# MLP start: accumulating-DMA residuals for the first weight splits, and a reordered second up-projection unit

A Trainium2 kernel in Tile, reviewed for correctness before it was run.

## The reference

~~~python
import math
import jax, jax.numpy as jnp
from jax import lax
import numpy as np
D_MODEL = 1024
BATCH = 1
SEQ = 512
DEPTH = 2
DEC_BATCH = 1
DEC_SEQ = 256
PAST_LEN = 128
N_MIXERS = 2
N_ATTN_LAYERS = (DEPTH + 1) // 2
N_CONV_LAYERS = DEPTH // 2
HEAD_DIM = 64
N_HEADS = D_MODEL // HEAD_DIM
N_KV_HEADS = N_HEADS // 4
Q_PER_KV = N_HEADS // N_KV_HEADS
WINDOW = 128
BLOCK = 128
N_BUCKETS = 32
MAX_DISTANCE = 128
CONV_WIDTH = 3
D_FF = 4 * D_MODEL
PLE_DIM = 256
EPS = 1e-6
NEG_INF = -1e30
kernel_name = "hybrid_swa_shortconv_encoder"
def rms_norm(x, g):
    xf = x.astype(jnp.float32)
    y = xf * lax.rsqrt(jnp.mean(xf * xf, axis=-1, keepdims=True) + EPS)
    return (y * g.astype(jnp.float32)).astype(x.dtype)
def t5_bucket(rel):
    half = N_BUCKETS // 2
    max_exact = half // 2
    ret = jnp.where(rel > 0, half, 0)
    n = jnp.abs(rel)
    nf = jnp.maximum(n, 1).astype(jnp.float32)
    large = max_exact + (jnp.log(nf / max_exact) / math.log(MAX_DISTANCE / max_exact)
                         * (half - max_exact)).astype(jnp.int32)
    large = jnp.minimum(large, half - 1)
    return ret + jnp.where(n < max_exact, n, large)
def band_geometry(rel_bias):
    rel = (jnp.arange(3 * BLOCK)[None, :] - BLOCK) - jnp.arange(BLOCK)[:, None]
    in_window = jnp.abs(rel) <= WINDOW
    bias = rel_bias[t5_bucket(rel)].astype(jnp.float32)
    bias = jnp.transpose(bias, (2, 0, 1)).reshape(N_KV_HEADS, Q_PER_KV, BLOCK, 3 * BLOCK)
    return bias, in_window
def window_attention(h, w_qkv, w_o, sink, band_bias, in_window):
    b, s, _ = h.shape
    nb = s // BLOCK
    qkv = h @ w_qkv
    nq = N_HEADS * HEAD_DIM
    nk = N_KV_HEADS * HEAD_DIM
    q = qkv[..., :nq].reshape(b, nb, BLOCK, N_KV_HEADS, Q_PER_KV, HEAD_DIM)
    k = qkv[..., nq:nq + nk].reshape(b, s, N_KV_HEADS, HEAD_DIM)
    v = qkv[..., nq + nk:].reshape(b, s, N_KV_HEADS, HEAD_DIM)
    pad = ((0, 0), (BLOCK, BLOCK), (0, 0), (0, 0))
    kp = jnp.pad(k, pad)
    vp = jnp.pad(v, pad)
    sink_logit = sink.astype(jnp.float32).reshape(1, N_KV_HEADS, Q_PER_KV, 1, 1)
    scale = HEAD_DIM ** -0.5
    def block_fn(n):
        qb = lax.dynamic_index_in_dim(q, n, axis=1, keepdims=False)
        kb = lax.dynamic_slice_in_dim(kp, n * BLOCK, 3 * BLOCK, axis=1)
        vb = lax.dynamic_slice_in_dim(vp, n * BLOCK, 3 * BLOCK, axis=1)
        key_pos = n * BLOCK - BLOCK + jnp.arange(3 * BLOCK)
        valid = in_window & ((key_pos >= 0) & (key_pos < s))[None, :]
        logits = jnp.einsum('bqgrd,bkgd->bgrqk', qb, kb,
                            preferred_element_type=jnp.float32) * scale + band_bias
        logits = jnp.where(valid, logits, NEG_INF)
        m = jnp.maximum(jnp.max(logits, axis=-1, keepdims=True), sink_logit)
        pexp = jnp.exp(logits - m)
        denom = jnp.sum(pexp, axis=-1, keepdims=True) + jnp.exp(sink_logit - m)
        probs = (pexp / denom).astype(vb.dtype)
        return jnp.einsum('bgrqk,bkgd->bqgrd', probs, vb)
    out = lax.map(block_fn, jnp.arange(nb))
    out = jnp.moveaxis(out, 0, 1).reshape(b, s, nq)
    return out @ w_o
def short_conv(h, w_in, conv_w, w_out):
    s = h.shape[1]
    b_gate, c_gate, u = jnp.split(h @ w_in, 3, axis=-1)
    z = c_gate * u
    half = CONV_WIDTH // 2
    zp = jnp.pad(z, ((0, 0), (half, half), (0, 0)))
    conv = zp[:, 0:s] * conv_w[0]
    for t in range(1, CONV_WIDTH):
        conv = conv + zp[:, t:t + s] * conv_w[t]
    return (b_gate * conv) @ w_out
def trunk(x, p, rel_bias, attn_w_qkv, attn_w_o, attn_sink, conv_w_in, conv_w, conv_w_out,
          mlp_w_up, mlp_w_down, ple_w_gate, ple_w_proj, norm_mix, norm_mlp, norm_ple, final_norm):
    band_bias, in_window = band_geometry(rel_bias)
    for i in range(DEPTH):
        j = i // N_MIXERS
        h = rms_norm(x, norm_mix[i])
        if i % N_MIXERS == 0:
            x = x + window_attention(h, attn_w_qkv[j], attn_w_o[j], attn_sink[j], band_bias, in_window)
        else:
            x = x + short_conv(h, conv_w_in[j], conv_w[j], conv_w_out[j])
        h = rms_norm(x, norm_mlp[i])
        x = x + jnp.square(jax.nn.relu(h @ mlp_w_up[i])) @ mlp_w_down[i]
        gate = jax.nn.sigmoid(rms_norm(x, norm_ple[i]) @ ple_w_gate[i])
        x = x + (p[i] @ ple_w_proj[i]) * gate
    return rms_norm(x, final_norm)
def setup_inputs(seed: int = 0) -> dict:
    key = jax.random.key(seed)
    ks = jax.random.split(key, 20)
    f32 = jnp.float32
    D = D_MODEL
    qkv_w = (N_HEADS + 2 * N_KV_HEADS) * HEAD_DIM
    def nrm(k, shape, scale):
        return jax.random.normal(k, shape, f32) * scale
    return {
        "x_prompt": nrm(ks[0], (BATCH, SEQ, D), 1.0),
        "x_sample": nrm(ks[1], (DEC_BATCH, DEC_SEQ, D), 1.0),
        "p_prompt": nrm(ks[2], (DEPTH, BATCH, SEQ, PLE_DIM), 1.0),
        "p_sample": nrm(ks[3], (DEPTH, DEC_BATCH, DEC_SEQ, PLE_DIM), 1.0),
        "rel_bias": nrm(ks[4], (N_BUCKETS, N_HEADS), 0.3),
        "attn_w_qkv": nrm(ks[5], (N_ATTN_LAYERS, D, qkv_w), D ** -0.5),
        "attn_w_o": nrm(ks[6], (N_ATTN_LAYERS, N_HEADS * HEAD_DIM, D), (N_HEADS * HEAD_DIM) ** -0.5),
        "attn_sink": nrm(ks[7], (N_ATTN_LAYERS, N_HEADS), 0.5),
        "conv_w_in": nrm(ks[8], (N_CONV_LAYERS, D, 3 * D), D ** -0.5),
        "conv_w": nrm(ks[9], (N_CONV_LAYERS, CONV_WIDTH, D), CONV_WIDTH ** -0.5),
        "conv_w_out": nrm(ks[10], (N_CONV_LAYERS, D, D), D ** -0.5),
        "mlp_w_up": nrm(ks[11], (DEPTH, D, D_FF), D ** -0.5),
        "mlp_w_down": nrm(ks[12], (DEPTH, D_FF, D), D_FF ** -0.5),
        "ple_w_gate": nrm(ks[13], (DEPTH, D, D), D ** -0.5),
        "ple_w_proj": nrm(ks[14], (DEPTH, PLE_DIM, D), PLE_DIM ** -0.5),
        "norm_mix": 1.0 + nrm(ks[15], (DEPTH, D), 0.05),
        "norm_mlp": 1.0 + nrm(ks[16], (DEPTH, D), 0.05),
        "norm_ple": 1.0 + nrm(ks[17], (DEPTH, D), 0.05),
        "final_norm": 1.0 + nrm(ks[18], (D,), 0.05),
    }
def reference(x_prompt, x_sample, p_prompt, p_sample, rel_bias, attn_w_qkv, attn_w_o, attn_sink,
              conv_w_in, conv_w, conv_w_out, mlp_w_up, mlp_w_down, ple_w_gate, ple_w_proj,
              norm_mix, norm_mlp, norm_ple, final_norm):
    y_prompt = trunk(x_prompt, p_prompt, rel_bias, attn_w_qkv, attn_w_o, attn_sink, conv_w_in, conv_w,
                     conv_w_out, mlp_w_up, mlp_w_down, ple_w_gate, ple_w_proj,
                     norm_mix, norm_mlp, norm_ple, final_norm)
    y_sample = trunk(x_sample, p_sample, rel_bias, attn_w_qkv, attn_w_o, attn_sink, conv_w_in, conv_w,
                     conv_w_out, mlp_w_up, mlp_w_down, ple_w_gate, ple_w_proj,
                     norm_mix, norm_mlp, norm_ple, final_norm)
    return (y_prompt, y_sample)
_drawn_inputs = setup_inputs
def setup_inputs(seed=0):
    import zlib
    import numpy as np
    out = dict(_drawn_inputs(seed))
    spreads = {}
    factors = {'attn_sink': 54.835, 'norm_ple': 6.243}
    for name, (base, spread) in spreads.items():
        noise = np.random.default_rng([zlib.crc32(name.encode()), seed]).standard_normal(out[name].shape)
        drawn = base * np.exp(spread * noise) if base else spread * noise
        out[name] = __import__('jax').numpy.asarray(drawn.astype(out[name].dtype))
    for name, factor in factors.items():
        out[name] = (out[name] * factor).astype(out[name].dtype)
    return out
~~~

## The kernel before

This version passed the check below.

Parts that the change does not touch are left out, as marked.

~~~python
import itertools
from contextlib import ExitStack
import numpy as np
import concourse.bass as bass
import concourse.tile as tile
from concourse import mybir
from concourse._compat import with_exitstack
from concourse.masks import make_identity
F32 = mybir.dt.float32
F32R = mybir.dt.float32r
AF = mybir.ActivationFunctionType
ALU = mybir.AluOpType
PSUM = bass.MemoryType.PSUM
DRAM = bass.MemoryType.DRAM
P = 128
D = 1024
KB = D // P
SEQS = (512, 256)
T = sum(SEQS)
HEADS, KV, HD = 16, 4, 64
REP = HEADS // KV
FF = 4096
EPS = 1e-6
NEG = -1e30
CH = 1024
BM, BS, BO, BT, BL = 1, 3, 1, 2, 5
NA = 1
FG = 4
NG = FF // (FG * P)
H = T // 2
SKEW = 511
ROWS = 32
EXP_LN = "natural_log_exp_and_others"
BACC = dict(dynamic_dma_scratch_size=512)
@with_exitstack
def trunk_kernel(ctx: ExitStack, tc: tile.TileContext, a: dict, out: bass.AP):
    nc = tc.nc
    act, dve, pe = nc.scalar, nc.vector, nc.tensor
    const = ctx.enter_context(tc.tile_pool(name="const", bufs=1))
    main = ctx.enter_context(tc.tile_pool(name="main", bufs=1))
    slots = ctx.enter_context(tc.tile_pool(name="slots", bufs=1))
    wp = ctx.enter_context(tc.tile_pool(name="wp", bufs=2))
    stat = ctx.enter_context(tc.tile_pool(name="stat", bufs=1))
    dram = ctx.enter_context(tc.tile_pool(name="dram", bufs=1, space=DRAM))
    act.preload_act_table_set(EXP_LN)
    tmp, turn, shift = None, 0, 0
    vec = const.tile([P, 7 * KB + 3 * KB], F32, name="vec")
# ... lines 48 to 51 left out
    sink = const.tile([P, HEADS], F32, name="sink")
    ident = const.tile([P, P], F32, name="ident")
    make_identity(nc, ident[:])
    ones32 = const.tile([P, P], F32, name="ones32")
    dve.memset(ones32[:], 1.0)
    ones = const.tile([P, P], F32R, name="ones")
    dve.tensor_copy(ones[:], ones32[:])
    eps = const.tile([P, 1], F32, name="eps")
    dve.memset(eps[:], EPS)
    def split(hi, lo, src):
        first = act.activation(hi, src, AF.Copy)
        dve.tensor_tensor(lo, src, hi.bitcast(F32), ALU.subtract)
        return first.ins
    def fetch(src):
        raw = wp.tile([P, CH], F32, name="wraw", bufs=3)
        nc.sync.dma_start(raw[:, : src.shape[1]], src)
        return raw
    def weight(src, n, raw=None, tag="w"):
# ... lines 70 to 73 left out
        hi, lo = (pool.tile([P, CH], F32R, tag=f"{tag}{p}", name=f"{tag}{p}", bufs=bufs) for p in ("hi", "lo"))
        split(hi[:, :m], lo[:, :m], raw[:, :m])
        return blocks(hi[:, :m], n), blocks(lo[:, :m], n)
    BANKS = {"A": 4, "C": 2, "B": 2}
    def bank(tag, name):
        return psum.tile([P, 512], F32, tag=tag, name=name, bufs=BANKS[tag])
# ... lines 80 to 89 left out
    def group2(ps, terms, first=True, last=True):
        n = len(terms)
        for i, (wh, wl, xh, xl) in enumerate(terms):
            for j, (w, x) in enumerate(((wh, xh), (wh, xl), (wl, xh))):
                for t, o, e in pieces(ps):
                    pe.matmul(t, lhsT=w, rhs=x[:, o:e], start=first and i == 0 and j == 0, stop=last and i == n - 1 and j == 2)
    def group(ps, terms, tokens=T):
        n = len(terms)
        for i, (wh, wl, xh, xl) in enumerate(terms):
# ... lines 99 to 109 left out
    def slot(i, name, dt=F32R, n=T):
        return (slots if i < 32 else more).tile([P, n], dt, tag=f"S{i}", name=name)
    def big(name, dt=F32):
        nonlocal turn
        if more is None:
            return tmp.tile([P, T], dt, tag="t", name=name)
        turn += 1
        return tmp.tile([P, T], dt, tag=f"q{turn % 6}", name=name, bufs=1)
# ... lines 118 to 124 left out
    class Norm:
# ... lines 126 to 145 left out
        def temp(self, name, dt=F32):
            if more is not None:
                return big(name, dt)[:, : self.n]
            return tmp.tile([P, T], dt, tag="n", name=name, bufs=3)[:, : self.n]
        aside = temp
        ready = False
        def acc_parts(self):
            ah, al = self.aside("ah", F32R), self.aside("al", F32R)
            self.last = split(ah, al, self.acc)
            return ah, al
        def table(self):
# ... lines 157 to 160 left out
        def sum_squares(self, psum, also=None, parts=None, tag=None):
# ... lines 162 to 168 left out
            if more is None:
                t = psum.tile([P, 1024], F32, tag="mm", name="ss")
# ... lines 171 to 181 left out
        def rstd_steps(self, psum, ss=None):
# ... lines 183 to 186 left out
            def logs():
# ... lines 188 to 190 left out
                for t, o, e in ss:
                    act.activation(ln[:, o:e], t, AF.Ln, scale=1.0 / D, bias=eps[:])
                act.activation(y, ln, AF.Exp, scale=-0.5)
                act.activation(ln, y, AF.Square)
            def newton():
                dve.scalar_tensor_tensor(v, ln, -0.5, v, ALU.mult, ALU.mult)
            def result():
                if self.rplace is None:
                    self.r = stat.tile([P, n], F32, tag="rstd", name=f"rstd_{self.name}")[:]
# ... lines 200 to 204 left out
    class Norm7(Norm):
# ... lines 206 to 216 left out
        def plain_block(self, m, xb):
            g = gain(self.i, m)
            if m < KB // 2:
                for j, t in enumerate((self.place(), slot(self.x12.pop(0), "x12"))):
                    src = xb[:, j * H : j * H + H]
                    hi, lo = t[:, :H], t[:, H:]
                    act.activation(hi, src, AF.Copy, scale=g)
                    dve.scalar_tensor_tensor(lo, src, g, hi.bitcast(F32), ALU.mult, ALU.subtract)
                    self.xs[("x11", "x12")[j]][m] = hi, lo
            else:
                hi, lo = self.place(), self.place()
                act.activation(hi[:], xb, AF.Copy, scale=g)
                dve.scalar_tensor_tensor(lo[:], xb, g, hi[:].bitcast(F32), ALU.mult, ALU.subtract)
                for j, k in enumerate(("x21", "x22")):
# ... lines 231 to 234 left out
        def combine(self, m):
            return self.copied(m, m + KB // 2).steps()
        def copied(self, *ms):
            self.q = getattr(self, "q", [])
            for m in ms:
                q = big("q")
                act.activation(q[:], x(m), AF.Copy, scale=gain(self.i, m))
                self.q.append(q)
            if len(self.q) == 2:
                (q1, q2), self.q = self.q, []
                return Sums(q1, q2, [self.free.pop(0) for _ in range(4)], self.xs, m % (KB // 2))
    class Sums:
# ... lines 247 to 259 left out
        def high(self, i):
            t = [slot(self.places[2 * i + p], "t7") for p in range(2)]
            act.activation(t[0][:], (self.q1, self.q2)[i][:], AF.Copy)
            self.keep(t, (("t1", "t3"), ("t4", "t2"))[i])
            self.t = self.t + [t] if i else [t]
        def low(self, i):
            hi, lo = self.t[i]
            dve.tensor_tensor(lo[:], (self.q1, self.q2)[i][:], hi[:].bitcast(F32), ALU.subtract)
        def steps(self):
            return [
                self.t13,
# ... lines 271 to 276 left out
    class Acts(Sums):
        def highx(self, i):
            q = (self.q1, self.q2)[i]
            if i == 0:
                t = slot(self.places[4], "act")
                self.x1 = t[:, :H], t[:, H:]
                act.activation(t[:, :H], q[:, :H], AF.Copy)
                self.xs["x11"][self.m] = self.x1
            else:
                self.x2 = [slot(self.places[5 + p], "act") for p in range(2)]
                act.activation(self.x2[0][:], q[:], AF.Copy)
                self.keep(self.x2, ("x21", "x22"))
        def lowx(self, i):
            if i == 0:
                hi, lo = self.x1
                dve.tensor_tensor(lo, self.q1[:, :H], hi.bitcast(F32), ALU.subtract)
            else:
                hi, lo = self.x2
                dve.tensor_tensor(lo[:], self.q2[:], hi[:].bitcast(F32), ALU.subtract)
    class Weights7:
        def __init__(self, src1, src2, plain=False):
            self.plain = plain
            self.raw = [fetch(src1), fetch(src2)]
            self.w, self.parts, self.due = {}, {}, set()
            if not plain:
                self.s = [more.tile([P, CH], F32, tag=f"sum{i}", name="sum", bufs=1) for i in range(2)]
        def sums32(self):
            (r1, r2), a = self.raw, self.s[0]
            dve.tensor_tensor(a[:, :512], r1[:, :512], r2[:, :512], ALU.add)
            dve.tensor_tensor(a[:, 512:], a[:, :512], r2[:, 512:], ALU.add)
        def sums14(self):
            (r1, r2), (a, b) = self.raw, self.s
            dve.tensor_tensor(b[:, :512], r2[:, :512], r2[:, 512:], ALU.add)
            dve.tensor_tensor(b[:, 512:], r1[:, 512:], a[:, 512:], ALU.add)
        def high(self, group):
            self.due.add(group)
            names = self.GROUPS[group]
            if group in ("s32", "s14"):
                src = self.s[group == "s14"][:]
            else:
                src = self.raw[group != "direct"][:, CH - 512 * len(names) :]
            n = len(names) * 512
            if group == "s32" or (self.plain and group == "direct"):
                tag = "z"
            else:
                tag = "v" if group == "w22" else None
            if tag is None:
                hi, lo = (wp.tile([P, CH], F32R, name=f"w{p}", bufs=2) for p in ("hi", "lo"))
            else:
                hi, lo = (more.tile([P, n], F32R, tag=f"{tag}{p}", name=f"{tag}{p}", bufs=1) for p in ("hi", "lo"))
            act.activation(hi[:], src, AF.Copy)
            self.parts[group] = hi, lo, src
            for i, k in enumerate(names):
                c = slice(512 * i, 512 * i + 512)
                self.w[k] = hi[:, c], lo[:, c]
        def low(self, group):
            if group not in self.due:
                return
            self.due.remove(group)
            hi, lo, src = self.parts[group]
            dve.tensor_tensor(lo[:], src, hi[:].bitcast(F32), ALU.subtract)
        def split(self, group):
            self.high(group)
            self.low(group)
        GROUPS = {
            "direct": ("w11", "w12"),
            "second": ("w21", "w22"),
            "s32": ("s3", "s2"),
            "s14": ("s1", "s4"),
            "w22": ("w22",),
        }
    def product7(ps, w, key, xs, start, step=P, col=0):
        hi, lo = w.w[key]
        rhs = xs[QS7[key]]
        ks = [(slice(step * i + col, step * i + col + P), rhs[i]) for i in range(512 // step)]
        terms = [(hi[:, c], p) for c, ps_ in ks for p in ps_] + [(lo[:, c], ps_[0]) for c, ps_ in ks]
        for i, (a, b) in enumerate(terms):
            pe.matmul(ps, lhsT=a, rhs=b, start=start and i == 0, stop=i == len(terms) - 1, skip_group_check=True)
    pj = [dram.tile([KB, P, T], F32, name=f"pj{l}") for l in range(2)]
    def mixer_attention():
        s1, s2 = ExitStack(), ExitStack()
        psum = s2.enter_context(tc.tile_pool(name="psK", bufs=3, space=PSUM))
        nonlocal tmp
        ap = s1.enter_context(tc.tile_pool(name="attn", bufs=2))
        tmp = s1.enter_context(tc.tile_pool(name="tmpA", bufs=3))
        KHI, KLO, QS = (0, 1, 4, 8), (2, 3, 5, 9), (6, 7, 14, 15, 10, 11, 12, 13)
        khh, kll, qst = {}, {}, {}
        def pair(j, name, dt=F32):
            return main.tile([P, 2, T], dt, tag=f"x{j}", name=name)
# ... lines 366 to 368 left out
        ET = mybir.EngineType
# ... lines 370 to 373 left out
        def products(terms):
            if not split_products:
                ps = psum.tile([P, 1024], F32, tag="mm", name="mm")
                group(ps, terms)
                yield ps[:, :T], 0, T
                return
            o = 0
            for i, n in enumerate(SEQS):
                ps = psum.tile([P, 512], F32, tag=f"mm{i}", name="mm", bufs=BM)
                group(ps, [(wh, wl, xh[:, o : o + n], xl[:, o : o + n]) for wh, wl, xh, xl in terms], n)
                yield ps[:, :n], o, o + n
                o += n
        def step(l, m, w, part, tag, vector):
            if tag == "L":
                t = ap.tile([P, T], F32, tag="L", name="pjs", bufs=BL)
            else:
                t = big("pjs")
            for ps, o, e in products(terms_of(w, part, col=m % 4 * P)):
                if vector:
                    dve.tensor_copy(t[:, o:e], ps)
                else:
                    act.activation(t[:, o:e], ps, AF.Copy)
            nc.sync.dma_start(pj[l][m], t[:])
        with tc.manual_schedule(engines=order):
            w0 = wp.tile([P, CH], F32, name="wraw", bufs=3)
            p0 = []
            for k in range(2):
                c = slice(512 * k, 512 * k + 512)
                nc.sync.dma_start(w0[:, c], a["proj"][0, 0, :, c])
                t = big("p")
                nc.sync.dma_start(t[:], a["p"][0, :, k, :])
                p0.append(t)
# ... lines 406 to 410 left out
            rb = ap.tile([32, HEADS], F32, name="rb", bufs=1)
            nc.sync.dma_start(rb[:], a["rel_bias"][:])
            oh = ap.tile([32, 512], F32, tag="bias", name="oh", bufs=2)
            nc.sync.dma_start(oh[:], a["onehot"][:])
            mk = ap.tile([HEADS, 512], F32, tag="bias", name="mk", bufs=2)
            nc.sync.dma_start(mk[:], a["mask"][:].broadcast_to([HEADS, 512]))
            nc.sync.dma_start(sink[:], a["sink"][:].broadcast_to([P, HEADS]))
            hi = wp.tile([P, CH], F32R, name="whi", bufs=2)
            lo = wp.tile([P, CH], F32R, name="wlo", bufs=2)
            part0 = [], []
            for k in range(2):
                c = slice(512 * k, 512 * k + 512)
                split(hi[:, c], lo[:, c], w0[:, c])
                ph, pl = slot(10 + k, "p0h"), slot(12 + k, "p0l")
                split(ph[:], pl[:], p0[k][:])
                part0[0].append(ph[:])
                part0[1].append(pl[:])
# ... lines 428 to 435 left out
            bp = psum.tile([P, 512], F32, tag="S", name="bp", bufs=2)
            pe.matmul(bp[:HEADS, :], lhsT=rb[:], rhs=oh[:], start=True, stop=True)
            brow = tmp.tile([HEADS, 512], F32, tag="t", name="brow")
# ... lines 439 to 442 left out
        with s1:
            rawv = [fetch(a["w_v"][:, :T])]
            wq.append(fetch(a["w_q"][1]))
            skew = dram.tile([HEADS, (ROWS + 1) * SKEW], F32, name="skew")
# ... lines 447 to 452 left out
            def keys(c, kps):
                t = big("kt")
                for ps, o, e in kps:
                    dve.tensor_tensor(t[:, o:e], ps, r[:, o:e], ALU.mult)
                hi = big("kh", F32R)
                lo = big("kl", F32R)
                split(hi[:], lo[:], t[:])
                for j in range(2):
                    g = 2 * c + j
# ... lines 462 to 468 left out
            def queries(c):
                w = wq[0] if c == 0 else weight(a["w_q"][c], KB, raw=wq[1] if c == 1 else None)
                t = big("qt")
                for ps, o, e in products(terms_of(w, xs)):
                    dve.scalar_tensor_tensor(t[:, o:e], ps, HD**-0.5, r[:, o:e], ALU.mult, ALU.mult)
                hi = big("qh", F32R)
                lo = big("ql", F32R)
                split(hi[:], lo[:], t[:])
                for j in range(2):
                    h = 2 * c + j
# ... lines 479 to 484 left out
            rc = ap.tile([P, T // P], F32, name="rc", bufs=1)
            rt = psum.tile([P, 512], F32, tag="S", name="rt", bufs=2)
# ... lines 487 to 490 left out
            vv = ap.tile([P, T // P, KV, 2, HD], F32R, name="vv", bufs=1)
# ... lines 492 to 498 left out
            def values(n):
                ps = psum.tile([P, 512], F32, tag="S", name="vp", bufs=2)
# ... lines 501 to 515 left out
            psum = s1.enter_context(tc.tile_pool(name="psA", bufs=BM, space=PSUM))
# ... lines 517 to 520 left out
            def attend(g):
                heads[g] = pair(g, "heads")
                bias = []
                for hp in range(2):
                    b = ap.tile([P, 2, 384], F32, name="bias", bufs=2)
# ... lines 526 to 533 left out
                for s in SEQS:
                    hi_blk = lo_blk + s // P
                    for n in range(lo_blk, hi_blk):
# ... lines 537 to 540 left out
                        mx = ap.tile([P, REP], F32, name="mx")
                        lg = []
                        for hp in range(2):
                            L = ap.tile([P, 2, 384], F32, tag="L", name="L", bufs=BL)
                            for j in range(2):
                                h = REP * g + 2 * hp + j
                                S = psum.tile([P, 512], F32, tag="S", name="S", bufs=BS)
# ... lines 548 to 562 left out
                        nm = ap.tile([P, REP], F32, name="nm")
                        dve.tensor_scalar(nm[:], mx[:], -1.0, None, ALU.mult)
                        es = ap.tile([P, REP], F32, name="es")
                        dve.tensor_tensor(es[:], sink[:, hs], mx[:], ALU.subtract)
                        act.activation(es[:], es[:], AF.Exp)
                        sm = ap.tile([P, REP], F32, name="sm")
# ... lines 569 to 579 left out
                        O = psum.tile([P, 512], F32, tag="O", name="O", bufs=BO)
                        for b in range(nk):
                            pt = psum.tile([P, 512], F32, tag="PT", name="pt", bufs=BT)
# ... lines 583 to 589 left out
                            ph = ap.tile([P, 512], F32R, name="ph", bufs=2)
                            pl = ap.tile([P, 512], F32R, name="pl", bufs=2)
# ... lines 592 to 595 left out
                        ot = ap.tile([64, 512], F32, name="ot", bufs=1)
# ... lines 597 to 660 left out
    psum = ctx.enter_context(tc.tile_pool(name="ps", bufs=8, space=PSUM))
    more = ctx.enter_context(tc.tile_pool(name="more", bufs=1))
    tmp = ctx.enter_context(tc.tile_pool(name="tmpB", bufs=1))
    pairs = [main.tile([P, 2, T], F32, tag=f"x{j}", name="x") for j in range(KB // 2)]
# ... lines 665 to 670 left out
    ET = mybir.EngineType
    PAIRED = [m + i for m in range(KB // 2) for i in (0, KB // 2)]
    def project_add(w, src, norm, first):
# ... lines 674 to 690 left out
        with tc.manual_schedule(engines={ET.Activation, ET.PE, ET.DVE}):
# ... lines 692 to 699 left out
            ps7 = product(7, w7)
            c.high("direct")
            add(PAIRED[6], ps)
            c.low("direct")
            norm.plain_block(PAIRED[6], x(PAIRED[6]))
            c.high("second")
            norm.square(PAIRED[6], x(PAIRED[6]))
            c.low("second")
            sums.high(0)
            sums.high(1)
# ... lines 710 to 715 left out
            norm.plain_block(m, x(m))
            sq = big("sq")
            act.activation(sq[:], x(m), AF.Square)
            sums = norm.copied(m)
# ... lines 720 to 722 left out
            sums.high(0)
            v.split("second")
            sums.t42()
            sums.high(1)
# ... lines 727 to 732 left out
    PLAIN = 2, 2
    def weave(*chains):
        for steps in itertools.zip_longest(*chains):
            for step in steps:
                if step:
                    step()
    def second_inputs(places):
        part = [], []
        ws = []
        def behind(i):
            if i < 2:
                raw = fetch(a["p"][1, :, i, :])
                hi, lo = (slot(places[2 * i + p], "p1") for p in range(2))
                split(hi[:], lo[:], raw[:, :T])
                part[0].append(hi[:])
                part[1].append(lo[:])
            elif i == 3:
                ws.append(weight(a["proj"][1, 1], 2))
            elif i == 5:
                ws.append(up_chunk(0, 0))
        def product(m):
# ... lines 754 to 776 left out
    def first_tail(norm, places, output, product, ws):
        pjs = []
        def copied(m):
            t = slot(places[m], "pjs", F32)
            for f, o, e in pieces(pjs[m]):
                act.activation(t[:, o:e], f, AF.Copy)
            nc.sync.dma_start(pj[1][KB // 2 + m], t[:])
        norm.ready = True
        c = ws[1]
        m6, m7 = PAIRED[6:]
        ps = [output(m) for m in (m6, m7)]
        pjs.extend(product(m) for m in range(KB // 2))
        add(m6, ps[0], xa[m6])
        norm.plain_block(m6, x(m6))
        norm.square(m6, x(m6))
        c.high("direct")
        add(m7, ps[1], xa[m7])
        norm.plain_block(m7, x(m7))
        c.low("direct")
        norm.square(m7, x(m7))
        copied(0)
        parts = norm.acc_parts()
        s0 = norm.copied(0, 4)
        copied(1)
        s0.t13()
        c.high("second")
        s0.high(0)
        c.low("second")
        copied(2)
        s0.t42()
        s0.high(1)
        s1 = norm.copied(1, 5)
        copied(3)
        s0.low(0)
        s0.low(1)
        return c, up_chunk(0, 1), parts, s1
    def mlp(l, norm, nxt, w, places, early, product=None, begun=None):
        xs = norm.xs
        r = parts = None
        todo = list(range(early, KB // 2))
        groups = [{k: {} for k in QS7.values()} for _ in range(NG)]
        pend = []
        def rectified(t, src, o, e, op):
            dve.scalar_tensor_tensor(t[:, o:e], src, 0.0, r[:, o:e], op, ALU.mult)
        def squared(t):
            act.activation(t[:], t[:], AF.Square)
        def acts_of(u, y1, y2, rest):
            own = places[7 * (u % 2) : 7 * (u % 2) + 7]
            e = Acts(y1, y2, own, groups[u // 2], u % 2)
            if u < 2 * NG - 2:
                return [
                    lambda: squared(rest),
                    lambda: e.highx(0),
                    lambda: (e.highx(1), e.lowx(0), e.lowx(1), e.t13()),
# ... lines 831 to 836 left out
            def whole(i, q):
                hi, lo = slot(own[2 * i], "act"), slot(own[2 * i + 1], "act")
                split(hi[:], lo[:], q[:])
                groups[u // 2].setdefault("whole", {})[u % 2, i] = hi[:], lo[:]
            return [lambda: squared(rest), lambda: whole(1, y2), lambda: whole(0, y1)]
        def late(n=1):
            for _ in range(n):
                if pend:
                    pend.pop(0)()
        def plain_block(ps, i, w, ks=range(KB)):
            for k in ks:
# ... lines 848 to 850 left out
                for j, (wt, part) in enumerate(((hi, 0), (hi, 1), (lo, 0))):
                    for o in range(2):
                        pe.matmul(
                            ps[o],
                            lhsT=wt[:, c],
                            rhs=xs[f"x{h + 1}{1 + o}"][m][part],
                            start=k == 0 and j == 0,
                            stop=k == KB - 1 and j == 2,
                        )
        def up_begun(u, w, make, then):
            nonlocal r
            v, parts, *sums = begun
            ps = [both(f"p{i + 1}", "A") for i in range(2)]
            if sums:
# ... lines 865 to 868 left out
            logs()
            v.split("direct")
            newton()
            result()
            r = norm.r
            y = [big(f"y{i + 1}") for i in range(2)]
            for i in range(2):
                if i:
                    plain_block(ps[1], 1, w)
                for o in range(2):
                    rectified(y[i], ps[i][o], H * o, H * o + H, ALU.max)
                if i == 0:
                    squared(y[0])
            pend.extend(acts_of(u, *y, y[1]))
            return v
        def up_first(ps, w, v, parts, s1):
            nonlocal r
            plain_block(ps[0], 0, w, range(4))
            ss = norm.sum_squares(psum, parts=parts, tag="C")
            plain_block(ps[0], 0, w, range(4, KB))
            plain_block(ps[1], 1, w)
            logs, newton, result = norm.rstd_steps(psum, ss)
            logs()
            s1.t13()
            s1.t42()
            s1.high(0)
            s1.high(1)
            newton()
            s2 = norm.copied(2, 6)
            result()
            r = norm.r
            s1.low(0)
            s1.low(1)
            v.high("direct")
            s2.t13()
            s2.high(0)
            v.low("direct")
            s2.t42()
            s2.high(1)
            s3 = norm.copied(3, 7)
            s2.low(0)
            s2.low(1)
            y = [big(f"y{i + 1}") for i in range(2)]
            for i in range(2):
                for o in range(2):
                    rectified(y[i], ps[i][o], H * o, H * o + H, ALU.max)
                if i == 0:
                    s3.t13()
                    s3.high(0)
                    squared(y[0])
                    s3.t42()
                    s3.high(1)
                    v.high("second")
                    s3.low(0)
                    s3.low(1)
                    v.low("second")
            pend.extend(acts_of(0, *y, y[1]))
            return v
        def up_plain(u, w, make, then):
            nonlocal r, parts
            ps = [both(f"p{i + 1}", {0: "AA", 1: "BC"}.get(u, "AA")[i]) for i in range(2)]
            known = r is not None
            y1 = y2 = None
            def rects(*which):
                for i, o in which:
                    rectified((y1, y2)[i], ps[i][o], H * o, H * o + H, ALU.max)
            order = [(i, ks, (0, 1)) for i in range(2) for ks in ((0, 6), (6, 8))]
            if known or parts:
                order = [(i, (0, 8), (o,)) for i in range(2) for o in (1, 0)]
            for n, (i, ks, sides) in enumerate(order):
                for k in range(*ks):
                    m, h = PAIRED[k] % (KB // 2), PAIRED[k] // (KB // 2)
                    c = slice(P * m, P * m + P)
                    hi, lo = w.w[f"w{i + 1}{h + 1}"]
                    for j, (wt, part) in enumerate(((hi, 0), (hi, 1), (lo, 0))):
                        for o in sides:
                            pe.matmul(
                                ps[i][o],
                                lhsT=wt[:, c],
                                rhs=xs[f"x{h + 1}{1 + o}"][m][part],
                                start=k == 0 and j == 0,
                                stop=k == KB - 1 and j == 2,
                            )
                if n == 0:
                    v = make()
                    if not known and not parts:
                        parts = norm.acc_parts()
                        norm.table()
                    rest, pend[:] = pend[:4], pend[4:]
                    split2 = [lambda: v.split("second")] if v.plain else []
                    soon = v.plain and len(todo) and product
                    weave(split2 + [lambda: v.split("direct")] if soon else [])
                    weave(rest, norm.combine(todo.pop(0)) if todo else [], [] if soon else split2)
                    if product and not known:
                        ss = norm.sum_squares(psum, parts=parts, tag="C")
                elif n == 1:
                    if not product and not known:
                        ss = norm.sum_squares(psum, parts=parts, tag="C")
                    if v.plain and not soon:
                        v.split("direct")
                    steps = [] if known else norm.rstd_steps(psum, ss)
                    for step in steps[:1]:
                        step()
                    sums = [] if v.plain else [v.sums32, v.sums14, lambda: v.split("direct")]
                    weave(norm.combine(todo.pop(0)) if todo else [], sums, pend)
                    pend.clear()
                    for step in steps[1:]:
                        step()
                    r = norm.r
                elif n == 2:
                    if not v.plain:
                        v.split("s32")
                    y1, y2 = big("y1"), big("y2")
                    rects((0, 1), (0, 0))
                    squared(y1)
                else:
                    rects((1, 1), (1, 0))
                    pend.extend(acts_of(u, y1, y2, y2))
            return v
        def up(u, w, make, then):
            first = u == PLAIN[l]
            w.low("s32")
            w.split("s14")
            if not first:
                late()
            v = make()
            seven = isinstance(v, Weights7)
            a = bank("A", "a")[:, :H]
# ... lines 997 to 999 left out
            c = bank("A" if first else "C", "c")[:, :H]
            act.activation(c, a, AF.Copy)
            late(3 if first else 1)
            w.split("w22")
            late()
            b = bank("A" if first else "B", "b")[:, :H]
            product7(b, w, "s3", xs, True)
            p = big("p")[:, :H]
            act.activation(p, b, AF.Copy)
            if seven:
                v.sums32()
            product7(a, w, "s2", xs, False)
            d = bank("B", "d")[:, :H]
            act.activation(d, a, AF.Copy)
            late(2)
            if seven:
                v.sums14()
                v.high("s32")
            late()
            product7(c, w, "w12", xs, False)
            if seven:
                v.high("direct")
            product7(a, w, "s1", xs, False)
            y1, y2 = big("y1"), big("y2")
            dve.tensor_tensor(y2[:, H:], a, p, ALU.add)
            rectified(y1, c, 0, H, ALU.max)
            late()
            if seven:
                v.low("direct")
            else:
                v = [then(0)]
            product7(d, w, "w22", xs, False)
            dve.tensor_tensor(y2[:, :H], d, p, ALU.add)
            rectified(y2, y2[:], 0, T, ALU.min)
            squared(y2)
            product7(a, w, "s4", xs, False)
            rectified(y1, a, H, T, ALU.max)
            pend.extend(acts_of(u, y1, y2, y1))
            return v
        def down(g, h, w, make, then):
            xg = groups[g]
            top, low = ([x(4 * h + 2 * i + s) for s in range(2)] for i in range(2))
# ... lines 1042 to 1044 left out
            def copies(tag, src):
                out = [bank(tag, tag)[:, :H] for _ in range(2)]
                for t, f in zip(out, src):
                    act.activation(t, f, AF.Copy)
                return out
            def added(dst, o, src, op):
                for t, f in zip(dst, src):
                    dve.tensor_tensor(t[:, o : o + H], t[:, o : o + H], f, op)
            w.low("s32")
            w.split("s14")
            if h == 0:
                late()
            v = make()
            a = [bank("A", "a")[:, :H] for _ in range(2)]
            products(a, "w11", True)
            c = copies("C", a)
            w.split("w22")
            v.sums32()
            b = [bank("B", "b")[:, :H] for _ in range(2)]
            products(b, "s3", True)
            p = big("p")
            for i in range(2):
                act.activation(p[:, i * H : i * H + H], b[i], AF.Copy)
            products(a, "s2", False)
            d = copies("B", a)
            for i in range(2):
                t = low[i].rearrange("p (a n) -> p a n", a=2)
                q = p[:, None, i * H : i * H + H].broadcast_to([P, 2, H])
                dve.tensor_tensor(t, t, q, ALU.subtract)
            v.sums14()
            v.high("s32")
            products(c, "w12", False)
            added(top, 0, c, ALU.add)
            v.high("direct")
            products(a, "s1", False)
            added(low, H, a, ALU.subtract)
            v.low("direct")
            products(d, "w22", False)
            added(low, 0, d, ALU.subtract)
            products(a, "s4", False)
            added(top, H, a, ALU.add)
            return v
        def last_down(chunks, then):
# ... lines 1088 to 1109 left out
        with tc.manual_schedule(engines={ET.Activation, ET.PE, ET.DVE}):
            for i, (job, *args) in enumerate(jobs):
                def make():
                    if i + 1 == len(jobs):
                        return None
# ... lines 1115 to 1142 left out
    def ple(norm, nxt):
        def place(m):
            return more.tile([P, CH], F32, tag=("sum0", "sum1", "zhi")[PAIRED.index(m) % 3], name="pr", bufs=1)
        def product(m, w):
            return gate(w, norm.xs, 0, T)
        def weights(i):
            return weight(a["gate"][0, PAIRED[i]], KB)
        def steps(i, gp):
            m = PAIRED[i]
            pr = place(m)
# ... lines 1153 to 1157 left out
            def sigmoid():
                nxt.gated = act.activation(t[:], t[:], AF.Sigmoid).ins
            def added():
                dve.tensor_tensor(t[:], pr[:, :T], t[:], ALU.mult)
                dve.tensor_tensor(x(m), x(m), t[:], ALU.add)
# ... lines 1163 to 1224 left out
    def last_ple(norm, full, rest, prs, ys, finals):
# ... lines 1226 to 1251 left out
        outs = [more.tile([P, CH], F32, tag=tag, name="o", bufs=1) for tag in ("sum0", "sum1", "zhi", "zlo")]
        left = list(range(KB))
        adds = []
        def gate_of(m):
# ... lines 1256 to 1261 left out
            return t, pr
        def added(m, t, pr):
            dve.tensor_tensor(t[:, :s1], pr[:, :s1], t[:, :s1], ALU.mult)
            dve.tensor_tensor(x(m, s0, s1), x(m, s0, s1), t[:, :s1], ALU.add)
        def squared(m):
            if m == 0:
                return act.activation(second.acc, x(m, s0, s1), AF.Square)
# ... lines 1269 to 1277 left out
        ET = mybir.EngineType
# ... lines 1279 to 1321 left out
    def mixer_conv(norm, w, v, norm_parts, held, finals, places, nxt):
        xs = norm.xs
        s0, s1 = SEQS
        Z = T + 3
# ... lines 1326 to 1342 left out
        def taps(i, p):
            m, n = p + i * (KB // 2), T + 1
            yr = []
            def second(t):
                dve.scalar_tensor_tensor(y[i][:, :n], z[i][:, t : t + n], tap(t, m), y[i][:, :n], ALU.mult, ALU.add)
            def times():
# ... lines 1349 to 1425 left out
        a_out = a["w_out"]
        def seven(kind, p, w, make, first, last):
            busy = kind == 2
            w.low("s32")
# ... lines 1430 to 1473 left out
        ET = mybir.EngineType
        with tc.manual_schedule(engines={ET.Activation, ET.PE, ET.DVE}):
            for i, (kind, p) in enumerate(jobs):
                def make():
                    return conv_weights(*jobs[i + 1]) if i + 1 < len(jobs) else None
                if i == 0:
# ... lines 1480 to 1574 left out
def kernel(**inputs):
# ... lines 1576 to 1579 left out
    for name, v in _layout(inputs).items():
        arrays[f"in_{name}"] = v
        args[name] = nc.dram_tensor(f"in_{name}", v.shape, mybir.dt.from_np(v.dtype), kind="ExternalInput").ap()
    out = nc.dram_tensor("out", (KB, P, T), F32, kind="ExternalOutput").ap()
# ... lines 1584 to 1590 left out
~~~

## The change

The change takes vector work off the start of each MLP. For the first plain weight chunks, the low half of the float32r split is built by writing `-hi` on the scalar engine and letting a gpsimd DMA add the weights from DRAM, instead of a vector subtract. When the MLP is entered with `begun`, the second up-projection unit gets its own fixed order. The previous unit's activation steps, the next chunk's sums and splits, and the rectifications are spread over its four matmul runs, and the last activation steps are left for the following unit.

~~~diff
--- before.py
+++ after.py
@@ -296,8 +296,9 @@
     class Weights7:
         def __init__(self, src1, src2, plain=False):
             self.plain = plain
             self.raw = [fetch(src1), fetch(src2)]
+            self.src = src1, src2
             self.w, self.parts, self.due = {}, {}, set()
             if not plain:
                 self.s = [more.tile([P, CH], F32, tag=f"sum{i}", name="sum", bufs=1) for i in range(2)]
         def sums32(self):
@@ -328,8 +329,14 @@
             self.parts[group] = hi, lo, src
             for i, k in enumerate(names):
                 c = slice(512 * i, 512 * i + 512)
                 self.w[k] = hi[:, c], lo[:, c]
+        def added(self, group):
+            self.high(group)
+            self.due.remove(group)
+            hi, lo, _ = self.parts[group]
+            act.activation(lo[:], hi[:].bitcast(F32), AF.Copy, scale=-1.0)
+            nc.gpsimd.dma_start(lo[:], self.src[group == "second"], accum_op=ALU.add)
         def low(self, group):
             if group not in self.due:
                 return
             self.due.remove(group)
@@ -798,11 +805,10 @@
         parts = norm.acc_parts()
         s0 = norm.copied(0, 4)
         copied(1)
         s0.t13()
-        c.high("second")
+        c.added("second")
         s0.high(0)
-        c.low("second")
         copied(2)
         s0.t42()
         s0.high(1)
         s1 = norm.copied(1, 5)
@@ -896,14 +902,13 @@
             newton()
             s2 = norm.copied(2, 6)
             result()
             r = norm.r
+            v.added("direct")
             s1.low(0)
             s1.low(1)
-            v.high("direct")
             s2.t13()
             s2.high(0)
-            v.low("direct")
             s2.t42()
             s2.high(1)
             s3 = norm.copied(3, 7)
             s2.low(0)
@@ -917,12 +922,11 @@
                     s3.high(0)
                     squared(y[0])
                     s3.t42()
                     s3.high(1)
-                    v.high("second")
+                    v.added("second")
                     s3.low(0)
                     s3.low(1)
-                    v.low("second")
             pend.extend(acts_of(0, *y, y[1]))
             return v
         def up_plain(u, w, make, then):
             nonlocal r, parts
@@ -948,9 +952,32 @@
                                 rhs=xs[f"x{h + 1}{1 + o}"][m][part],
                                 start=k == 0 and j == 0,
                                 stop=k == KB - 1 and j == 2,
                             )
-                if n == 0:
+                if n == 0 and begun:
+                    v = make()
+                    y1, y2 = big("y1"), big("y2")
+                    steps, pend[:] = pend[:], []
+                    steps[0]()
+                    v.sums32()
+                    steps[1]()
+                    steps[2]()
+                    v.split("direct")
+                    steps[3]()
+                    steps[4]()
+                    v.split("s32")
+                elif begun and n < 3:
+                    if n == 1:
+                        rects((0, 1), (0, 0))
+                        steps[5]()
+                        v.sums14()
+                        squared(y1)
+                    else:
+                        rects((1, 1))
+                elif begun:
+                    rects((1, 0))
+                    pend.extend(steps[6:] + acts_of(u, y1, y2, y2))
+                elif n == 0:
                     v = make()
                     if not known and not parts:
                         parts = norm.acc_parts()
                         norm.table()
~~~

## The check

The check is the build for the chip, then a run in the instruction-level simulator with its race detector on. The run must end, and the outputs must be finite and agree with the reference within bounds. The ways it can end:

A. it passes
B. a data race: two accesses to the same memory (SBUF, PSUM or DRAM) that nothing orders, a PSUM bank conflict among them
C. a semaphore race: a wait that different increments can meet, or an increment or clear that is not ordered with a wait and can change what the wait sees
D. deadlock or hang: instructions wait on each other for ever, whether the build finds the cycle, the simulator stops, or the run times out
E. NaN or inf turns up in an output or on the way
F. wrong values: finite, but they differ from the reference by more than the check allows
G. a read of memory that was never written or still holds another tile's data, or an access out of bounds
H. the build refuses the kernel: no space, an operand or instruction that the hardware rules do not allow, or a check of the builder such as low-precision accumulation
I. the chip stops the program with an error

## The review, before the run

**Accumulating DMA (`added`).** ACT writes `hi`, then `lo = -hi`, and Pool adds `self.src[group == "second"]`. The index matches `raw[group != "direct"]`, and both groups span the full 1024 columns. Tile orders the ACT write, the DMA and the matmul reads of `lo`. `-hi + src` is the same residual as before. `due.remove` stops a second subtraction. Safe in order and value.

**Legality of that DMA.** The Trainium skill (DMA: Bandwidth & Descriptors) allows accumulate and cast only from GpSimd, and counts a float32r destination as a cast. The queue is right, but this DMA both casts and accumulates. `dynamic_dma_scratch_size=512` also leaves a small ring. A 128-row transfer is about 9 descriptors per engine, perhaps 17 with the extra read. At 16 B each that is 272 B, so it probably fits. Some risk of a build refusal remains.

**`zhi`/`zlo`, one buffer.** `v.split("s32")` now sits at `n == 0`, while the `n == 1` matmuls still read `w11`/`w12` from the old tile. The release waits for those matmuls. They need only inputs already made in unit 0, the finished weight DMA and a B bank, so ACT stalls but no cycle forms.

**`whi`/`wlo`, two buffers.** The next `direct` split takes unit 0's `second` slot. All of that slot's readers are earlier on PE. Safe.

**PSUM and `rects`.** With `known` true the order is (0,1), (0,0), (1,1), (1,0). Each `rects` call follows the matmuls it needs. Safe.

**`big` rotation.** Unit 0's `y` tiles are next claimed by unit 2's `y1`, after the deferred reads. Safe.

**`pend` accounting: least trusted.** The old branch emptied `pend` before appending unit 1's steps. The new one runs `steps[0]` to `steps[5]` and then does `pend.extend(steps[6:] + acts_of(u, y1, y2, y2))`.

- `acts_of` shows three lambdas and six hidden lines. After the tuple that ends in `e.t13()`, those fit `t42`, `high(0)`, `high(1)`, `low(0)`, `low(1)` and the bracket. That makes 8 steps, so `steps[6:]` is two lows and `pend` holds 2 + 8 = 10.
- Unit 2 has `first` true. Its visible pops are `late(3 if first else 1)`, `late()`, `late(2)`, `late()`, `late()`, which is 8.
- The hidden lines after `a = bank("A", "a")` must hold the `w11` product. The other two lines look like another `if not first: late()`. That would explain the 3 (one plus two skipped) and would give later units 8 pops for 8 steps.
- The 8 pops run unit 0's two lows and unit 1's steps 0 to 5, ending at `high(1)`. Unit 1's `low(0)` and `low(1)` remain.
- The next job should be `down(0, 0)`, because unit 2's activations reuse unit 0's `places`. It pops once, at `if h == 0: late()`, which runs `low(0)`.

So `low(1)` of unit 1 would be emitted only in unit 3. `high(1)` has already registered the tiles through `keep(..., ("t4", "t2"))`, so no Python lookup fails. `product7` then multiplies by the `lo` part of those entries for `rhs[1]`. That tile's only write comes later in the code, so its slot is unwritten or still belongs to an earlier tile. Before the change the count was 8 against 8.

This closes safely only if hidden code pops one more step before the down products, or if `acts_of` has 7 entries. No visible line shows either. If Tile stops it earlier, it would look like a slot deadlock.

**Other points.** `todo` must be empty when `begun` is set. `first_tail` and `up_first` together visibly combine all four pairs. `Copy` with `scale=-1.0` is ordinary.

A 28, B 2, C 1, D 12, E 3, F 4, G 35, H 14, I 1.

Forecast: G

## The result

The version deadlocked.

~~~text
DeadlockException: Deadlock detected!
Tile wraw_4613 (needed by I-4614, InstDMACopy from kernel.py::67) is waiting for a slot of tag 'wraw' (without tag= or offset=, a tile's tag is its name) of pool 'wp' (bufs=3); all of that tag's slots are held by wraw_4465, wraw_4467, wraw_4611.
Tile y2_4572 (needed by I-4573, InstTensorTensor from kernel.py::1051) is waiting for a slot of tag 'q2' of pool 'tmpB' (bufs=1); all of that tag's slots are held by y1_4152.
If the tiles on a line above must be live at the same time, raise bufs= for their tag or give some of them another tag.
  line 1611, in kernel: with tile.TileContext(nc) as tc:
~~~

## The repair

A later version passed the same check. Against the failing version:

~~~diff
--- before.py
+++ after.py
@@ -947,38 +947,37 @@
                     for j, (wt, part) in enumerate(((hi, 0), (hi, 1), (lo, 0))):
                         for o in sides:
                             pe.matmul(
                                 ps[i][o],
                                 lhsT=wt[:, c],
                                 rhs=xs[f"x{h + 1}{1 + o}"][m][part],
                                 start=k == 0 and j == 0,
                                 stop=k == KB - 1 and j == 2,
                             )
-                if n == 0 and begun:
+                if begun and n == 0:
                     v = make()
-                    y1, y2 = big("y1"), big("y2")
+                elif begun and n == 1:
                     steps, pend[:] = pend[:], []
                     steps[0]()
                     v.sums32()
                     steps[1]()
                     steps[2]()
                     v.split("direct")
                     steps[3]()
                     steps[4]()
                     v.split("s32")
-                elif begun and n < 3:
-                    if n == 1:
-                        rects((0, 1), (0, 0))
-                        steps[5]()
-                        v.sums14()
-                        squared(y1)
-                    else:
-                        rects((1, 1))
+                    y1, y2 = big("y1"), big("y2")
+                    rects((0, 1), (0, 0))
+                    steps[5]()
+                    v.sums14()
+                    squared(y1)
+                elif begun and n == 2:
+                    rects((1, 1))
                 elif begun:
                     rects((1, 0))
                     pend.extend(steps[6:] + acts_of(u, y1, y2, y2))
                 elif n == 0:
                     v = make()
                     if not known and not parts:
                         parts = norm.acc_parts()
                         norm.table()
                     rest, pend[:] = pend[:4], pend[4:]
@@ -1020,19 +1019,19 @@
                 late()
             v = make()
             seven = isinstance(v, Weights7)
             a = bank("A", "a")[:, :H]
             product7(a, w, "w11", xs, True)
             if not first:
                 late()
             c = bank("A" if first else "C", "c")[:, :H]
             act.activation(c, a, AF.Copy)
-            late(3 if first else 1)
+            late(5 if first else 1)
             w.split("w22")
             late()
             b = bank("A" if first else "B", "b")[:, :H]
             product7(b, w, "s3", xs, True)
             p = big("p")[:, :H]
             act.activation(p, b, AF.Copy)
             if seven:
                 v.sums32()
             product7(a, w, "s2", xs, False)
~~~

## Which parts matter

Each of these was run through the same check:

- only the part of the repair at lines 1029 to 1029 (from `late(3 if first else 1)`) of the failing version: passed the check

## Why

The fault is in the bookkeeping of `pend`. The accumulating DMA has no part in it.

**How many steps wait.** Before the change, `up_plain` emptied `pend` in unit 1 and then added that unit's own steps. Eight steps waited: three printed lambdas and, by the line count, five hidden ones ending in `low(0)` and `low(1)`. Unit 2 has `first` true and pops 3+1+2+1+1 = 8. The new branch runs only `steps[0]` to `steps[5]`, then does `pend.extend(steps[6:] + acts_of(u, y1, y2, y2))`. Ten steps wait, and `late(3 if first else 1)` was left alone. Two steps of unit 1, its lows, outlive unit 2 and stand in front of unit 2's eight.

**Where it closes.** `big` has six tags with one buffer each. From unit 2's `y1` the calls are `y1`, `y2`, `p` of `down(0,0)`, `p` of `down(0,1)`, then `p`, `y1`, `y2` of unit 3. Unit 3's `y2` is six calls later, so it needs the tag of unit 2's `y1`. The hidden job list is inferred, but two `down` jobs between units 2 and 3 are what makes unit 3's `y2` meet unit 2's `y1`.

Before line 1051 of unit 3, the pops after unit 2's extend are one in `down(0,0)`, one at unit 3's start, and 1+1+1+2+1 = 6 more. That is eight. Two go to unit 1's lows, so only steps 0 to 5 of unit 2 have run. Its `low(0)`, which reads `y1`, comes at the `late()` after line 1051.

**Numbers.** Tiles and instructions each take one number. From `wraw_4465`, the printed statements of an `up` unit reach 4552, and the next tile, `y1`, is 4571. The gap of 18 is steps 0 to 5: 1+2+7+2+3+3, taking two instructions each for the hidden `t13` and `t42`. Continuing with one instruction per low gives 4611 for the next fetch, as printed. So `y1_4152` is read as unit 2's and `y2_4572` as unit 3's.

**Who waits for whom.** In code order: `y1_4152`; the write I-4573 to `y2_4572`; then `low(0)`, the reader that would free `y1_4152`. Both of the last two are vector instructions inside `manual_schedule`. I-4573 waits for the slot, and `low(0)` stands behind I-4573.

The `wraw` line follows from this. `wraw_4465` is still to be read by `v.low("direct")`, also behind I-4573. `wraw_4467` awaits the next job's `w22` split. `wraw_4611` fills the third slot, so the later `wraw_4613` waits.

**Repair.** `late(5 if first else 1)` makes unit 2 pop ten. `pend` is then empty before unit 2's steps are added, and unit 3 reaches line 1051 after eight pops of unit 2's own eight steps, `low(0)` among them. Run alone, this line passed. It is a cure, because it also puts unit 1's `low(1)` ahead of the down products that use its result.

Moving the steps, `big` calls and splits from `n == 0` to `n == 1` was not needed. No run of that part alone is shown; by the count it would still leave ten steps for eight pops.

Not settled: which layer's MLP this is, and the exact text of the hidden steps.

## On a chip

The build stops, so no program reaches a chip. By the code, the emitted order would make the vector engine wait on its own later instruction. If only the `y1` slot were freed, unit 1's `low(1)` would still be emitted after the two `down` jobs that read its tile, so they would multiply by unwritten or old bytes. This rests on the code and was not run.

## The review in hindsight

The review found the cause: ten steps in `pend`, eight pops, two lows left over. It chose G where the result was D.

The step that went wrong is "**`big` rotation.** Unit 0's `y` tiles are next claimed by unit 2's `y1`, after the deferred reads. Safe." The count is one off: U0 `y1`, `y2`, U1 `y1`, `y2`, U2 `p`, `y1`, `y2` gives unit 0's `y1` to unit 2's `y2`. More important, the rotation was followed for unit 0's tiles only. The delay that the review works out afterwards, under `pend` accounting, moves unit 2's own steps back by two, and its tiles were never checked.

One more unit would have shown it. Take `big` through two `down` jobs and unit 3, and count eight pops up to `dve.tensor_tensor(y2[:, H:], a, p, ALU.add)`. Unit 2's `low(0)` is the ninth.

The predicted read of unit 1's `low(1)` tile before its write does follow from the same count. But a slot deadlock is found when the kernel is built, so it is met before any simulated read. The review allowed that "If Tile stops it earlier, it would look like a slot deadlock", but said so of the `low(1)` tile and not of unit 2's `y1`, and it ranked D well below G.

## What to carry to other kernels

When a change leaves more work in a deferred queue, count pushes against pops for every later unit until the queue is level again. For each rotating buffer under `manual_schedule`, check that the last deferred reader is emitted before the code that reuses its slot. Where one backlog could cause both an unwritten read and a slot cycle, look for the cycle first, because the build reports it before anything runs.
